# A change to a kernel

A Trainium2 kernel in Tile for eight cores. Each change is traced through the code before it is run; then its result is given, and at the end why.

## The inputs

From the reference program:

~~~python
D_MODEL = 1024
BATCH = 1
SEQ = 2048
DEPTH = 1
GLA_HEADS = 4
GLA_DK = 64
GLA_DV = 128
GLA_KEY_W = GLA_HEADS * GLA_DK
GLA_VAL_W = GLA_HEADS * GLA_DV
GLA_GATE_RANK = 16
GLA_GATE_NORMALIZER = 16.0
GLA_CHUNK = 64
POOL_GROUPS = 4
POOL_WINDOWS = (2, 4, 8, 16)
POOL_W = D_MODEL // 2
POOL_GW = POOL_W // POOL_GROUPS
IN_WIDTHS = (GLA_KEY_W, GLA_KEY_W, GLA_VAL_W, GLA_VAL_W, GLA_GATE_RANK, POOL_W, D_MODEL, D_MODEL)
D_IN = sum(IN_WIDTHS)
N_GROUPS = 4
EXPERTS_PER_GROUP = 8
N_EXPERTS = N_GROUPS * EXPERTS_PER_GROUP
TOP_K_IN_GROUP = 2
D_EXPERT = 256
MOE_BLOCK = 128
NORM_EPS = 1e-6
kernel_name = "hybrid_gla_pool_hmoe_block"
_drawn_inputs = setup_float32
def setup_float32(seed: int = 0) -> dict:
    key = jax.random.key(0)
    ks = jax.random.split(key, 24)
    L, D = DEPTH, D_MODEL
    nrm = lambda k, shape, s: jax.random.normal(k, shape, jnp.float32) * s
    return {
        "x": nrm(ks[0], (BATCH, SEQ, D), 1.0),
        "norm1_g": 1.0 + nrm(ks[1], (L, D), 0.05),
        "w_in": nrm(ks[2], (L, D, D_IN), D ** -0.5),
        "w_alpha_up": nrm(ks[3], (L, GLA_GATE_RANK, GLA_KEY_W), GLA_GATE_RANK ** -0.5),
        "b_alpha": nrm(ks[4], (L, GLA_KEY_W), 0.1),
        "gla_norm_g": 1.0 + nrm(ks[5], (L, GLA_VAL_W), 0.05),
        "w_gla_branch": nrm(ks[6], (L, GLA_VAL_W, D), GLA_VAL_W ** -0.5),
        "pool_w": nrm(ks[7], (L, POOL_GROUPS, POOL_GW, POOL_GW), POOL_GW ** -0.5),
        "pool_scale": 1.0 + nrm(ks[8], (L, POOL_W), 0.05),
        "w_pool_branch": nrm(ks[9], (L, POOL_W, D), POOL_W ** -0.5),
        "w_out": nrm(ks[10], (L, D, D), D ** -0.5),
        "norm2_g": 1.0 + nrm(ks[11], (L, D), 0.05),
        "w_router_group": nrm(ks[12], (L, D, N_GROUPS), D ** -0.5),
        "b_router_group": nrm(ks[13], (L, N_GROUPS), 0.01),
        "w_router_expert": nrm(ks[14], (L, N_GROUPS, D, EXPERTS_PER_GROUP), D ** -0.5),
        "b_router_expert": nrm(ks[15], (L, N_GROUPS, EXPERTS_PER_GROUP), 0.01),
        "w_exp_gate": nrm(ks[16], (L, N_EXPERTS, D, D_EXPERT), D ** -0.5),
        "w_exp_up": nrm(ks[17], (L, N_EXPERTS, D, D_EXPERT), D ** -0.5),
        "w_exp_down": nrm(ks[18], (L, N_EXPERTS, D_EXPERT, D), D_EXPERT ** -0.5),
        "norm_f_g": 1.0 + nrm(ks[19], (D,), 0.05),
    }
def setup_float32(seed=0):
    import zlib
    import numpy as np
    out = dict(_drawn_inputs(seed))
    spreads = {}
    factors = {'b_router_group': 6.509, 'b_router_expert': 4.598}
    for name, (base, spread) in spreads.items():
        noise = np.random.default_rng([zlib.crc32(name.encode()), seed]).standard_normal(out[name].shape)
        drawn = base * np.exp(spread * noise) if base else spread * noise
        out[name] = __import__('jax').numpy.asarray(drawn.astype(out[name].dtype))
    for name, factor in factors.items():
        out[name] = (out[name] * factor).astype(out[name].dtype)
    return out
def setup_inputs():
    return {k: jnp.asarray(v).astype(jnp.bfloat16) for k, v in setup_float32(0).items()}
~~~

## The kernel

This version passes the check below.

~~~python
import numpy as np
import ml_dtypes
import concourse.bass as bass
from concourse import mybir
from concourse.libnrt import PhysicalAddress, get_dma_mask_from_physical, logical_to_physical_core_id
BF = mybir.dt.bfloat16
F32 = mybir.dt.float32
U32 = mybir.dt.uint32
ACT = mybir.ActivationFunctionType
ALU = mybir.AluOpType
AX = mybir.AxisListType
T = 256
HALO = 16
D = 1024
EPS = 1e-6
CAP = 32
GROUPS = [list(range(8))]
AXES = ("core_a", "core_b", "hbm")
CQ, CK, CV, CR, CA, CU, CGG, CGP = 0, 256, 512, 1024, 1536, 1552, 2064, 3088
LNEXP, EXPTANH, SILU = "natural_log_exp_and_others", "exp_and_others", "silu_and_others"
def input_shard_spec():
    return {
        "x": (None, AXES, None),
        "w_exp_gate": (None, AXES, None, None),
        "w_exp_up": (None, AXES, None, None),
        "w_exp_down": (None, AXES, None, None),
    }
def _const_table():
    p = np.arange(128)
    ident = np.eye(128)
    causal = ((p[:, None] // 64) == (p[None, :] // 64)) & (p[:, None] <= p[None, :])
    tri = p[:, None] < p[None, :]
    ones = np.ones((128, 128))
    row = lambda a: np.broadcast_to(a[None], (128, a.size))
    t = np.concatenate([ident, causal, tri, ones, ones / 128.0, row(np.arange(1, 33)), row(np.arange(32)),
                        row(np.arange(32) // 8)], axis=1)
    return np.ascontiguousarray(t.astype(ml_dtypes.bfloat16))
C_ID, C_CAUSAL, C_TRI, C_ONES, C_MEAN, C_IOTA1, C_IOTA0, C_GIOTA, C_END = 0, 128, 256, 384, 512, 640, 672, 704, 736
def _core_table():
    rows = []
    for pid in range(8):
        m = np.zeros((8, 8))
        for c in range(8):
            for j in range(8):
                if c < j < pid:
                    m[c, j] = 1.0
        add = np.where(np.arange(8) < pid, 0.0, -1e30)
        sel = (np.arange(8) == pid - 1) * 1.0
        corr = np.ones((4, 16))
        if pid == 0:
            for g, w in enumerate((2, 4, 8, 16)):
                corr[g] = w / np.minimum(np.arange(16) + 1.0, w)
        rows.append(np.concatenate([m.ravel(), add, sel, corr.ravel()]))
    t = np.stack(rows)[:, None, :]
    return np.ascontiguousarray(np.broadcast_to(t, (8, 128, t.shape[-1])), dtype=np.float32)
K_M, K_ADD, K_SEL, K_CORR, K_END = 0, 64, 72, 80, 144
V_G1, V_BAL, V_GNG, V_PSC, V_G2, V_END = 0, 8, 10, 14, 18, 26
V_SPLIT = 10
class _Pinned:
    def __init__(self, tc, eng):
        self._tc, self._eng = tc, eng
    def __getattr__(self, name):
        f = getattr(self._eng, name)
        return lambda *a, **k: self._tc.keep_in_program_order(f(*a, **k))
def kernel(tc, ins, outs):
    nc = tc.nc
    v, g, sy = nc.vector, nc.gpsimd, nc.sync
    s, pe = _Pinned(tc, nc.scalar), _Pinned(tc, nc.tensor)
    sq = nc.scalar
    out = outs[0]
    ctab = nc.inline_tensor(_const_table())
    ktab = nc.inline_tensor(_core_table())
    from contextlib import ExitStack
    with ExitStack() as st:
        P = st.enter_context(tc.sbuf_pool(name="persist", bufs=1))
        BIG = st.enter_context(tc.sbuf_pool(name="big", bufs=1))
        PS = st.enter_context(tc.tile_pool(name="ps", bufs=8, space=bass.MemoryType.PSUM))
        def ps(dtype=F32, n=512):
            return PS.tile([128, n], dtype, name="ps", tag="ps")
        w_in = BIG.tile([128, 8, 4112], BF, name="w_in", offset=0)
        OB = 65792
        wgla = BIG.tile([128, 4, 1024], BF, name="wgla", offset=OB)
        wpool = BIG.tile([128, 4, 1024], BF, name="wpool", offset=OB + 8192)
        wout = BIG.tile([128, 8, 1024], BF, name="wout", offset=OB + 16384)
        cbf = P.tile([128, C_END], BF, name="cbf")
        kst = P.tile([128, K_END], F32, name="kst")
        xt = P.tile([128, 2, D], BF, name="xt")
        gfb = P.tile([128, D], BF, name="gfb")
        vrow = P.tile([V_SPLIT, 128], BF, name="vrow")
        vrow2 = P.tile([V_END - V_SPLIT, 128], BF, name="vrow2")
        vec = P.tile([128, V_END], F32, name="vec")
        wal = P.tile([16, 256], BF, name="wal")
        plw = P.tile([128, 4, 128], BF, name="plw")
        wrb = P.tile([128, 8, 36], BF, name="wrb")
        brb = P.tile([128, 36], BF, name="brb")
        mT = P.tile([128, 8, T], BF, name="mT")
        PA_cm = tc.sbuf_pool(name="pa", bufs=1)
        PA = PA_cm.__enter__()
        hT = PA.tile([128, 8, T], BF, name="hT")
        sg = PA.tile([128, 8, T], BF, name="sg")
        sp = PA.tile([128, 8, T], BF, name="sp")
        srecv = PA.tile([128, 8, 322], F32, name="srecv")
        win = ins["w_in"][0].rearrange("(k p) c -> p k c", p=128)
        x3d = ins["x"][0].rearrange("(i p) d -> i p d", p=128)
        def vload(q, tile_, nm, o, n):
            q.dma_start(out=tile_[o:o + n, :], in_=ins[nm][0].rearrange("(k p) -> k p", p=128))
        sy.dma_start(out=xt[:, 0], in_=x3d[0])
        sq.dma_start(out=cbf[:], in_=ctab[:, :])
        vload(sy, vrow, "norm1_g", V_G1, 8)
        sy.dma_start(out=xt[:, 1], in_=x3d[1])
        vload(sy, vrow, "b_alpha", V_BAL, 2)
        sy.dma_start(out=w_in[:, :, CA:CU], in_=win[:, :, CA:CU])
        sy.dma_start(out=wal[:], in_=ins["w_alpha_up"][0])
        sy.dma_start(out=w_in[:, :, CQ:CV], in_=win[:, :, CQ:CV])
        sy.dma_start(out=w_in[:, :, CV:CR], in_=win[:, :, CV:CR])
        sy.dma_start(out=w_in[:, :, CU:CGG], in_=win[:, :, CU:CGG])
        vload(sy, vrow2, "gla_norm_g", V_GNG - V_SPLIT, 4)
        vload(sy, vrow2, "pool_scale", V_PSC - V_SPLIT, 4)
        vload(sy, vrow2, "norm2_g", V_G2 - V_SPLIT, 8)
        sy.dma_start(out=w_in[:, :, CR:CA], in_=win[:, :, CR:CA])
        pid = sy.partition_id()
        sy.dma_start(out=kst[:], in_=ktab[bass.ds(pid, 1)].rearrange("o p n -> (o p) n"))
        for c in range(CGG, 4112, 512):
            sy.dma_start(out=w_in[:, :, c:c + 512], in_=win[:, :, c:c + 512])
        def late_loads(after):
            first = sy.dma_start(out=plw[:], in_=ins["pool_w"][0].rearrange("g c d -> c g d"))
            tc.add_manual_dep(first.ins, after.ins.name, mybir.DependencyInfo(mybir.DependencyClass.Sync, mybir.DependencyReason.DATA),
                              reason="exchange first")
            sy.dma_start(out=wpool[:], in_=ins["w_pool_branch"][0].rearrange("(k p) c -> p k c", p=128))
            sy.dma_start(out=wgla[:], in_=ins["w_gla_branch"][0].rearrange("(k p) c -> p k c", p=128))
            sy.dma_start(out=wout[:], in_=ins["w_out"][0].rearrange("(k p) c -> p k c", p=128))
            for gi in range(4):
                sy.dma_start(out=wrb[:, :, 8 * gi:8 * gi + 8],
                             in_=ins["w_router_expert"][0, gi].rearrange("(k p) e -> p k e", p=128))
            sy.dma_start(out=wrb[:, :, 32:36], in_=ins["w_router_group"][0].rearrange("(k p) e -> p k e", p=128))
            sy.dma_start(out=brb[:, 0:32],
                         in_=ins["b_router_expert"][0].rearrange("(o g) e -> o (g e)", o=1).broadcast_to([128, 32]))
            sy.dma_start(out=brb[:, 32:36], in_=ins["b_router_group"][0:1, :].broadcast_to([128, 4]))
            sy.dma_start(out=gfb[:], in_=ins["norm_f_g"].rearrange("(o d) -> o d", o=1).broadcast_to([128, D]))
        ident = cbf[:, C_ID:C_ID + 128]
        causal = cbf[:, C_CAUSAL:C_CAUSAL + 128]
        tri = cbf[:, C_TRI:C_TRI + 128]
        ones = cbf[:, C_ONES:C_ONES + 128]
        mean = cbf[:, C_MEAN:C_MEAN + 128]
        iota1 = cbf[:, C_IOTA1:C_IOTA1 + 32]
        iota0 = cbf[:, C_IOTA0:C_IOTA0 + 32]
        giota = cbf[:, C_GIOTA:C_GIOTA + 32]
        vc = lambda o: vec[:, o:o + 1]
        epsb = P.tile([128, 1], F32, name="epsb")
        reset = PA.tile([128, T], F32, name="reset")
        v.memset(epsb[:], EPS)
        g.memset(reset[:], 1.0)
        g.memset(reset[:, ::64], 0.0)
        qpad = PA.tile([128, 2, 2, T], BF, name="qpad")
        kpad = PA.tile([128, 4, 256], BF, name="kpad")
        g.memset(qpad[64:128, :, 0, :], 0.0)
        g.memset(qpad[0:64, :, 1, :], 0.0)
        g.memset(kpad[:], 0.0)
        def rstd_from(dst, ss, n):
            s.activation(dst, ss, ACT.Ln, scale=1.0 / n, bias=epsb[:dst.shape[0]])
            s.activation(dst, dst, ACT.Exp, scale=-0.5)
        s.preload_act_table_set(LNEXP)
        h0 = PA.tile([128, 2, D], BF, name="h0", tag="h0")
        junk = PA.tile([128, 2, D], BF, name="junk", tag="junk")
        ss1 = PA.tile([128, 2], F32, name="ss1")
        rs1 = PA.tile([128, 2], F32, name="rs1")
        s.activation(junk[:, 0], xt[:, 0], ACT.Square, accum_out=ss1[:, 0:1])
        v.scalar_tensor_tensor(junk[:, 1], xt[:, 1], 1.0, xt[:, 1], op0=ALU.mult, op1=ALU.mult, accum_out=ss1[:, 1:2])
        for i in range(2):
            rstd_from(rs1[:, i:i + 1], ss1[:, i:i + 1], D)
            v.tensor_scalar(h0[:, i], xt[:, i], rs1[:, i:i + 1], None, op0=ALU.mult)
        pvec = ps(BF, 1024)
        pe.transpose(pvec[:, 0:V_SPLIT], vrow[:], ident[:V_SPLIT, :V_SPLIT])
        v.tensor_copy(vec[:, 0:V_SPLIT], pvec[:, 0:V_SPLIT])
        for i in range(2):
            pt = ps(BF, 1024)
            for k in range(8):
                pe.transpose(pt[:, k * 128:(k + 1) * 128], h0[:, i, k * 128:(k + 1) * 128], ident)
            for q in range(2):
                if (i, q) == (1, 0):
                    for k in range(4):
                        s.activation(hT[:, k, 128:256], pt[:, k * 128:(k + 1) * 128], ACT.Copy, scale=vc(V_G1 + k))
                else:
                    v.tensor_tensor(hT[:, 4 * q:4 * q + 4, i * 128:(i + 1) * 128],
                                    pt[:, q * 512:(q + 1) * 512].rearrange("p (k t) -> p k t", k=4),
                                    vec[:, V_G1 + 4 * q:V_G1 + 4 * q + 4].unsqueeze(2).broadcast_to([128, 4, 128]), op=ALU.mult)
        def proj(dst, col, m=128):
            for k in range(8):
                pe.matmul(dst, lhsT=w_in[:, k, col:col + m], rhs=hT[:, k, :], start=k == 0, stop=k == 7)
        pal = ps()
        proj(pal[:16, 0:T], CA, m=16)
        alow = PA.tile([16, T], BF, name="alow")
        v.tensor_copy(alow[:], pal[:16, 0:T])
        pk = ps()
        proj(pk[:, 0:T], CK)
        pz = ps()
        for hp in range(2):
            pe.matmul(pz[:, hp * T:(hp + 1) * T], lhsT=wal[:, hp * 128:(hp + 1) * 128], rhs=alow[:], start=True, stop=True)
        proj(pk[:, T:2 * T], CK + 128)
        za = PA.tile([128, 2, T], F32, name="za", tag="f2k", bufs=5)
        zm = PA.tile([128, 2, T], F32, name="zm", tag="f2k", bufs=5)
        for hp in range(2):
            s.activation(za[:, hp, :], pz[:, hp * T:(hp + 1) * T], ACT.Abs, bias=vc(V_BAL + hp))
            v.tensor_scalar(zm[:, hp, :], pz[:, hp * T:(hp + 1) * T], vc(V_BAL + hp), 0.0, op0=ALU.add, op1=ALU.min)
        s.activation(za[:], za[:], ACT.Exp, scale=-1.0)
        s.activation(za[:], za[:], ACT.Ln, bias=1.0)
        v.tensor_tensor(zm[:], zm[:], za[:], op=ALU.subtract)
        bc = PA.tile([128, 2, T], F32, name="bc", tag="f2k", bufs=5)
        for hp in range(2):
            v.tensor_tensor_scan(bc[:, hp, :], reset[:], zm[:, hp, :], 0.0, op0=ALU.mult, op1=ALU.add)
        eb = PA.tile([128, 2, T], F32, name="eb", tag="f2k", bufs=5)
        enb = PA.tile([128, 2, T], F32, name="enb", tag="f2k", bufs=5)
        s.activation(enb[:], bc[:], ACT.Exp, scale=-1.0 / 16)
        s.activation(eb[:], bc[:], ACT.Exp, scale=1.0 / 16)
        dec = PA.tile([128, 2, 4], F32, name="dec")
        v.tensor_copy(dec[:], eb[:, :, 63::64])
        kdec = PA.tile([128, 2, T], BF, name="kdec")
        kend = PA.tile([128, 2, T], BF, name="kend")
        pq = ps()
        for hp in range(2):
            proj(pq[:, hp * T:(hp + 1) * T], CQ + hp * 128)
        v.tensor_tensor(kdec[:], pk[:].rearrange("p (h t) -> p h t", h=2), enb[:], op=ALU.mult)
        for hp in range(2):
            v.tensor_tensor(kend[:, hp, :].rearrange("p (n t) -> p n t", n=4),
                            kdec[:, hp, :].rearrange("p (n t) -> p n t", n=4),
                            dec[:, hp, :].unsqueeze(2).broadcast_to([128, 4, 64]), op=ALU.mult)
        pq3 = pq[:].rearrange("p (h t) -> p h t", h=2)
        vt = PA.tile([128, 2, 512], BF, name="vt")
        for i in range(2):
            pv = ps()
            for k in range(8):
                pe.matmul(pv[:], lhsT=hT[:, k, i * 128:(i + 1) * 128], rhs=w_in[:, k, CV:CR], start=k == 0, stop=k == 7)
            s.copy(vt[:, i, :], pv[:])
        N = HALO + T
        uu = PA.tile([128, 4, N], F32, name="uu")
        for a in range(2):
            pu = ps()
            for b in range(2):
                proj(pu[:, b * T:(b + 1) * T], CU + (2 * a + b) * 128)
            s.copy(uu[:, 2 * a:2 * a + 2, HALO:], pu[:].rearrange("p (b t) -> p b t", b=2))
        pvec = ps(BF, 1024)
        nv = V_END - V_SPLIT
        pe.transpose(pvec[:, 0:nv], vrow2[:], ident[:nv, :nv])
        s.copy(vec[:, V_SPLIT:], pvec[:, 0:nv])
        for i in range(2):
            pt = ps(BF, 1024)
            for hp in range(2):
                pe.transpose(pt[:, hp * 128:(hp + 1) * 128], kend[:, hp, i * 128:(i + 1) * 128], ident)
            s.copy(kpad[0:64, 2 * i, :], pt[0:64, 0:256])
            v.tensor_copy(kpad[64:128, 2 * i + 1, :], pt[64:128, 0:256])
        inc = PA.tile([128, 4, 2, 128], F32, name="inc")
        for n in range(4):
            pi = ps()
            for hp in range(2):
                pe.matmul(pi[:, hp * 256:(hp + 1) * 256], lhsT=kpad[:, n, hp * 128:(hp + 1) * 128],
                          rhs=vt[:, n // 2, hp * 256:(hp + 1) * 256], start=True, stop=True)
            pi3 = pi[:].rearrange("p (h x) -> p h x", h=2)
            s.copy(inc[0:64, n], pi3[0:64, :, 0:128])
            v.tensor_copy(inc[64:128, n], pi3[64:128, :, 128:256])
        spay = PA.tile([128, 322], F32, name="spay")
        t2 = PA.tile([128, 2, 128], F32, name="t2")
        t3 = PA.tile([128, 2, 128], F32, name="t3")
        g.tensor_copy(spay[:, 258:322].rearrange("p (a t) -> p a t", a=4), uu[:, :, T:N])
        v.tensor_reduce(spay[:, 256:258], bc[:, :, 63::64], axis=AX.X, op=ALU.add)
        for hp in range(2):
            v.scalar_tensor_tensor(t2[:, hp], inc[:, 0, hp], dec[:, hp, 1:2], inc[:, 1, hp], op0=ALU.mult, op1=ALU.add)
            v.scalar_tensor_tensor(t3[:, hp], t2[:, hp], dec[:, hp, 2:3], inc[:, 2, hp], op0=ALU.mult, op1=ALU.add)
            last = v.scalar_tensor_tensor(spay[:, hp * 128:(hp + 1) * 128], t3[:, hp], dec[:, hp, 3:4], inc[:, 3, hp],
                                          op0=ALU.mult, op1=ALU.add)
        with tc.collective(replica_groups=GROUPS, shared_outs=[srecv[:]], sems=1) as cc:
            n_ = cc.remote_dma_broadcast_einops(srecv[:], spay[:], remote_sem=cc.sems[0], repeat="R p f -> S p R f")
            cc.wait_inc(cc.sems[0], n_, acquire=[srecv[:]])
        late_loads(last)
        for c in range(2):
            a, b = 64 * c, 64 * c + 64
            v.scalar_tensor_tensor(qpad[a:b, :, c, :], pq3[a:b], 0.125, eb[a:b], op0=ALU.mult, op1=ALU.mult)
        dcum = PA.tile([128, 2, 4], F32, name="dcum")
        v.tensor_tensor(dcum[:, :, 2:3], dec[:, :, 0:1], dec[:, :, 1:2], op=ALU.mult)
        v.tensor_tensor(dcum[:, :, 3:4], dcum[:, :, 2:3], dec[:, :, 2:3], op=ALU.mult)
        scT = PA.tile([128, 2, 2, 2, 128], BF, name="scT")
        for i in range(2):
            for hp in range(2):
                psx = ps()
                pe.matmul(psx[:, 0:256].rearrange("p (c t) -> p c t", c=2), lhsT=kdec[:, hp, i * 128:(i + 1) * 128],
                          rhs=qpad[:, hp, :, i * 128:(i + 1) * 128], start=True, stop=True)
                v.tensor_tensor(scT[:, i, hp], psx[:, 0:256].rearrange("p (c t) -> p c t", c=2),
                                causal.unsqueeze(1).broadcast_to([128, 2, 128]), op=ALU.mult)
        s.preload_act_table_set(EXPTANH)
        rr = PA.tile([128, 4, T], BF, name="rr")
        th = PA.tile([128, 4, T], F32, name="th", tag="th")
        for a in range(2):
            pr = ps()
            for b in range(2):
                proj(pr[:, b * T:(b + 1) * T], CR + (2 * a + b) * 128)
            pr3 = pr[:].rearrange("p (b t) -> p b t", b=2)
            s.activation(th[:, 2 * a:2 * a + 2], pr3, ACT.Tanh, scale=0.5)
            v.scalar_tensor_tensor(rr[:, 2 * a:2 * a + 2], th[:, 2 * a:2 * a + 2], 1.0, pr3, op0=ALU.add, op1=ALU.mult)
        def gate(col, dst, a):
            pg = ps()
            for b in range(2):
                proj(pg[:, b * T:(b + 1) * T], col + (2 * a + b) * 128)
            s.activation(dst[:, 2 * a:2 * a + 2], pg[:].rearrange("p (b t) -> p b t", b=2), ACT.Tanh, scale=0.5)
        gate(CGG, sg, 0)
        gate(CGG, sg, 1)
        lw3 = PA.tile([128, 2, 8, 8], F32, name="lw3")
        lw = PA.tile([128, 2, 8], F32, name="lw")
        for hp in range(2):
            v.tensor_tensor(lw3[:, hp], kst[:, K_M:K_M + 64].rearrange("p (c j) -> p c j", c=8),
                            srecv[:, :, 256 + hp].unsqueeze(1).broadcast_to([128, 8, 8]), op=ALU.mult)
        v.tensor_reduce(lw[:], lw3[:], axis=AX.X, op=ALU.add)
        v.tensor_tensor(lw[:], lw[:], kst[:, K_ADD:K_ADD + 8].unsqueeze(1).broadcast_to([128, 2, 8]), op=ALU.add)
        s.activation(lw[:], lw[:], ACT.Exp, scale=1.0 / 16)
        S0 = PA.tile([128, 2, 128], F32, name="S0")
        Sb = PA.tile([128, 4, 2, 128], BF, name="Sb")
        for hp in range(2):
            f = slice(hp * 128, hp * 128 + 128)
            v.tensor_scalar(S0[:, hp], srecv[:, 0, f], lw[:, hp, 0:1], None, op0=ALU.mult)
            for c in range(1, 7):
                v.scalar_tensor_tensor(S0[:, hp], srecv[:, c, f], lw[:, hp, c:c + 1], S0[:, hp], op0=ALU.mult, op1=ALU.add)
            v.tensor_copy(Sb[:, 0, hp], S0[:, hp])
            v.scalar_tensor_tensor(Sb[:, 1, hp], S0[:, hp], dec[:, hp, 0:1], inc[:, 0, hp], op0=ALU.mult, op1=ALU.add)
            v.scalar_tensor_tensor(Sb[:, 2, hp], S0[:, hp], dcum[:, hp, 2:3], t2[:, hp], op0=ALU.mult, op1=ALU.add)
            v.scalar_tensor_tensor(Sb[:, 3, hp], S0[:, hp], dcum[:, hp, 3:4], t3[:, hp], op0=ALU.mult, op1=ALU.add)
        gate(CGG, sg, 2)
        gate(CGG, sg, 3)
        gate(CGP, sp, 0)
        oT = PA.tile([128, 4, T], BF, name="oT")
        o2 = PA.tile([128, 4, T], BF, name="o2", tag="junk")
        on = PA.tile([128, 4, T], F32, name="on", tag="th")
        ro = PA.tile([128, 4, T], F32, name="ro", tag="h0")
        pms = []
        for hp in range(2):
            po = ps()
            po3 = po[:].rearrange("p (c t) -> p c t", c=2)
            first = True
            for i in range(2):
                for c in range(2):
                    h = 2 * hp + c
                    pe.matmul(po3[:, c, i * 128:(i + 1) * 128], lhsT=vt[:, i, h * 128:(h + 1) * 128],
                              rhs=scT[:, i, hp, c, :], start=first, stop=False, skip_group_check=True)
                    first = False
            for n in range(4):
                pe.matmul(po3[:, :, n * 64:(n + 1) * 64], lhsT=Sb[:, n, hp], rhs=qpad[:, hp, :, n * 64:(n + 1) * 64],
                          start=False, stop=n == 3, skip_group_check=True)
            hs = slice(2 * hp, 2 * hp + 2)
            s.activation(o2[:, hs], po3, ACT.Square)
            for c in range(2):
                h = 2 * hp + c
                v.scalar_tensor_tensor(on[:, h], po3[:, c], vc(V_GNG + h), rr[:, h], op0=ALU.mult, op1=ALU.mult)
        hsel = PA.tile([128, 64, 8], F32, name="hsel", tag="f2k", bufs=5)
        v.tensor_tensor(hsel[:], srecv[:, :, 258:322].rearrange("p c x -> p x c"),
                        kst[:, K_SEL:K_SEL + 8].unsqueeze(1).broadcast_to([128, 64, 8]), op=ALU.mult)
        v.tensor_reduce(uu[:, :, 0:HALO], hsel[:].rearrange("p (a t) c -> p a t c", a=4), axis=AX.X, op=ALU.add)
        sA = PA.tile([128, 4, N], F32, name="sA")
        sB = PA.tile([128, 3, N], F32, name="sB")
        v.tensor_tensor(sA[:, :, 1:N], uu[:, :, 1:N], uu[:, :, 0:N - 1], op=ALU.add)
        v.tensor_tensor(sB[:, :, 3:N], sA[:, 1:4, 3:N], sA[:, 1:4, 1:N - 2], op=ALU.add)
        v.tensor_tensor(sA[:, 2:4, 7:N], sB[:, 1:3, 7:N], sB[:, 1:3, 3:N - 4], op=ALU.add)
        v.tensor_tensor(sB[:, 2:3, 15:N], sA[:, 3:4, 15:N], sA[:, 3:4, 7:N - 8], op=ALU.add)
        dT = PA.tile([128, 4, T], BF, name="dT")
        for gi, (src, w) in enumerate(((sA[:, 0], 2), (sB[:, 0], 4), (sA[:, 2], 8), (sB[:, 2], 16))):
            g.tensor_tensor(src[:, HALO:2 * HALO], src[:, HALO:2 * HALO],
                            kst[:, K_CORR + 16 * gi:K_CORR + 16 * gi + 16], op=ALU.mult)
            v.scalar_tensor_tensor(dT[:, gi], src[:, HALO:N], 1.0 / w, uu[:, gi, HALO:N], op0=ALU.mult, op1=ALU.subtract)
        mix = PA.tile([128, 4, T], BF, name="mix")
        gate(CGP, sp, 1)
        gate(CGP, sp, 2)
        for a in range(2):
            pm = ps()
            for b in range(2):
                gi = 2 * a + b
                pe.matmul(pm[:, b * T:(b + 1) * T], lhsT=plw[:, gi, :], rhs=dT[:, gi, :], start=True, stop=True)
            v.tensor_tensor(mix[:, 2 * a:2 * a + 2], pm[:].rearrange("p (b t) -> p b t", b=2),
                            vec[:, V_PSC + 2 * a:V_PSC + 2 * a + 2].unsqueeze(2).broadcast_to([128, 2, T]), op=ALU.mult)
        gate(CGP, sp, 3)
        for hp in range(2):
            pm_ = ps()
            pe.matmul(pm_[:], lhsT=mean, rhs=o2[:, 2 * hp:2 * hp + 2].rearrange("p c t -> p (c t)"), start=True, stop=True)
            pms.append(pm_)
        s.preload_act_table_set(LNEXP)
        for hp in range(2):
            hs = slice(2 * hp, 2 * hp + 2)
            s.activation(ro[:, hs], pms[hp][:].rearrange("p (c t) -> p c t", c=2), ACT.Ln, bias=epsb[:])
            s.activation(ro[:, hs], ro[:, hs], ACT.Exp, scale=-0.5)
            v.scalar_tensor_tensor(oT[:, hs], on[:, hs], 0.5, ro[:, hs], op0=ALU.mult, op1=ALU.mult)
        m1 = PA.tile([128, 8, T], F32, name="m1")
        for a in range(4):
            pyp = ps()
            for b in range(2):
                d0 = (2 * a + b) * 128
                for k in range(4):
                    pe.matmul(pyp[:, b * T:(b + 1) * T], lhsT=wpool[:, k, d0:d0 + 128], rhs=mix[:, k, :], start=k == 0, stop=k == 3)
            ds = slice(2 * a, 2 * a + 2)
            v.scalar_tensor_tensor(m1[:, ds], sp[:, ds], 1.0, pyp[:].rearrange("p (b t) -> p b t", b=2), op0=ALU.add, op1=ALU.mult)
        for a in range(4):
            pyg = ps()
            for b in range(2):
                d0 = (2 * a + b) * 128
                for k in range(4):
                    pe.matmul(pyg[:, b * T:(b + 1) * T], lhsT=wgla[:, k, d0:d0 + 128], rhs=oT[:, k, :], start=k == 0, stop=k == 3)
            ds = slice(2 * a, 2 * a + 2)
            m2 = PA.tile([128, 2, T], F32, name="m2", tag="f2k", bufs=5)
            v.scalar_tensor_tensor(m2[:], sg[:, ds], 1.0, pyg[:].rearrange("p (b t) -> p b t", b=2), op0=ALU.add, op1=ALU.mult)
            (v if a % 2 else g).tensor_tensor(mT[:, ds], m1[:, ds], m2[:], op=ALU.add)
        PA_cm.__exit__(None, None, None)
        PC = st.enter_context(tc.sbuf_pool(name="pc", bufs=1, reuse_waits="tile"))
        wg, wu, wd = [], [], []
        for j in range(4):
            o = j * 12288
            wg.append(BIG.tile([128, 8, 256], BF, name=f"wg{j}", offset=o))
            wu.append(BIG.tile([128, 8, 256], BF, name=f"wu{j}", offset=o + 4096))
            wd.append(BIG.tile([128, 2, 1024], BF, name=f"wd{j}", offset=o + 8192))
            sy.dma_start(out=wg[j][:], in_=ins["w_exp_gate"][0, j].rearrange("(k p) f -> p k f", p=128))
            sy.dma_start(out=wu[j][:], in_=ins["w_exp_up"][0, j].rearrange("(k p) f -> p k f", p=128))
            sy.dma_start(out=wd[j][:], in_=ins["w_exp_down"][0, j].rearrange("(k p) f -> p k f", p=128))
        yr = BIG.tile([128, 4, 2, D], BF, name="yr", offset=49152)
        recv = BIG.tile([128, 4, 8, 256], BF, name="recv", offset=OB)
        yb = BIG.tile([128, 4, 2, D], BF, name="yb", offset=OB + 16384)
        R = lambda name, shape, dt=F32: PC.tile([128] + shape, dt, name=name)
        x2 = R("x2", [2, D])
        h2b = PC.tile([128, 2, D], BF, name="h2b", tag="h2b")
        x2T = R("x2T", [2, 2, 8, 128], BF)
        xhl = R("xhl", [2, 2, D], BF)
        jk2 = R("jk2", [D], BF)
        rs2 = R("rs2", [2])
        L = R("L", [2, 40])
        wr, wrh, br = R("wr", [8, 36]), R("wrh", [2, 8, 36], BF), R("br", [36])
        g.memset(L[:, :, 36:40], -1e30)
        v.tensor_tensor(wr[:], wrb[:], vec[:, V_G2:V_G2 + 8].unsqueeze(2).broadcast_to([128, 8, 36]), op=ALU.mult)
        v.tensor_copy(wrh[:, 0], wr[:])
        v.tensor_tensor(wrh[:, 1], wr[:], wrh[:, 0], op=ALU.subtract)
        g.tensor_copy(br[:], brb[:])
        NP = 4
        ss2 = R("ss2", [2, NP])
        pieces = {0: ((0, 512), (512, 512)), 1: ((0, 512), (512, 256), (768, 256))}
        plog = {}
        def outproj(i, q):
            o, n = pieces[i][q]
            px = ps()
            for k in range(8):
                pe.matmul(px[:, 0:n], lhsT=mT[:, k, i * 128:(i + 1) * 128], rhs=wout[:, k, o:o + n], start=k == 0, stop=k == 7)
            f = slice(o, o + n)
            v.scalar_tensor_tensor(xhl[:, i, 0, f], px[:, 0:n], 0.5, xt[:, i, f], op0=ALU.mult, op1=ALU.add)
            v.scalar_tensor_tensor(x2[:, i, f], px[:, 0:n], 0.5, xt[:, i, f], op0=ALU.mult, op1=ALU.add)
            (v if i else g).tensor_tensor(xhl[:, i, 1, f], x2[:, i, f], xhl[:, i, 0, f], op=ALU.subtract)
            s.activation(jk2[:, f], x2[:, i, f], ACT.Square, accum_out=ss2[:, i, q:q + 1])
        def trans(i, q, hl):
            o, n = pieces[i][q]
            k0, kn = o // 128, n // 128
            pt = ps(BF, 1024)
            for kk in range(kn):
                pe.transpose(pt[:, kk * 128:(kk + 1) * 128], xhl[:, i, hl, (k0 + kk) * 128:(k0 + kk + 1) * 128], ident)
            (v.tensor_copy if hl else s.copy)(x2T[:, i, hl, k0:k0 + kn], pt[:, 0:n].rearrange("p (k t) -> p k t", k=kn))
        def raw_logits(i, q, hl):
            if i not in plog:
                plog[i] = ps()
            o, n = pieces[i][q]
            for k in range(o // 128, (o + n) // 128):
                for wq in ((0,) if hl else (0, 1)):
                    pe.matmul(plog[i][:, 0:36], lhsT=x2T[:, i, hl, k], rhs=wrh[:, wq, k], start=(k, hl, wq) == (0, 0, 0),
                              stop=(k, hl) == (7, 1))
        def rstd2(i):
            n = len(pieces[i])
            v.tensor_reduce(rs2[:, i:i + 1], ss2[:, i, 0:n], axis=AX.X, op=ALU.add)
            rstd_from(rs2[:, i:i + 1], rs2[:, i:i + 1], D)
            s.activation(h2b[:, i], x2[:, i], ACT.Copy, scale=rs2[:, i:i + 1])
        mx, mi, mf = R("mx", [2, 2, 8]), R("mi", [2, 2, 8], U32), R("mf", [2, 2, 2])
        pen, em = R("pen", [2, 32]), R("em", [2, 32])
        M1, M2, M, W = R("M1", [2, 32], BF), R("M2", [2, 32], BF), R("M", [2, 32], BF), R("W", [2, 32])
        Q = R("Q", [2, 32], BF)
        def choose(i):
            v.scalar_tensor_tensor(L[:, i, 0:36], plog[i][:, 0:36], rs2[:, i:i + 1], br[:], op0=ALU.mult, op1=ALU.add)
            v.max(mx[:, i, 0], L[:, i, 32:40])
            v.max_index(mi[:, i, 0], mx[:, i, 0], L[:, i, 32:40])
            v.tensor_copy(mf[:, i, 0], mi[:, i, 0, 0:2])
            v.tensor_scalar(pen[:, i], giota, mf[:, i, 0, 0:1], -1e30, op0=ALU.not_equal, op1=ALU.mult)
            v.tensor_tensor(em[:, i], L[:, i, 0:32], pen[:, i], op=ALU.add)
            v.max(mx[:, i, 1], em[:, i])
            v.max_index(mi[:, i, 1], mx[:, i, 1], em[:, i])
            v.tensor_copy(mf[:, i, 1], mi[:, i, 1, 0:2])
            v.tensor_scalar(M1[:, i], iota0, mf[:, i, 1, 0:1], None, op0=ALU.is_equal)
            v.scalar_tensor_tensor(M[:, i], iota0, mf[:, i, 1, 1:2], M1[:, i], op0=ALU.is_equal, op1=ALU.add)
        def position(i):
            pp = ps()
            if i == 0:
                pe.matmul(pp[:, 0:32], lhsT=tri, rhs=M[:, 0], start=True, stop=True)
            else:
                pe.matmul(pp[:, 0:32], lhsT=ones, rhs=M[:, 0], start=True, stop=False)
                pe.matmul(pp[:, 0:32], lhsT=tri, rhs=M[:, 1], start=False, stop=True)
            v.scalar_tensor_tensor(Q[:, i], pp[:, 0:32], 1.0, M[:, i], op0=ALU.add, op1=ALU.mult)
        oh = R("oh", [2, 4, 256], BF)
        ohw = R("ohw", [2, 4, 256], BF)
        wct = R("wct", [4, 2, 2, 128], BF)
        def one_hot(i, j):
            v.tensor_tensor(oh[:, i, j].rearrange("p (h c a) -> p h c a", h=2, c=8),
                            Q[:, i, j::4].unsqueeze(1).unsqueeze(3).broadcast_to([128, 2, 8, 16]),
                            iota1.rearrange("p (h a) -> p h a", h=2).unsqueeze(2).broadcast_to([128, 2, 8, 16]),
                            op=ALU.is_equal)
        outproj(0, 0)
        outproj(0, 1)
        trans(0, 0, 0)
        outproj(1, 0)
        trans(0, 0, 1)
        trans(0, 1, 0)
        trans(0, 1, 1)
        outproj(1, 1)
        rstd2(0)
        for q, hl in ((0, 0), (0, 1), (1, 0), (1, 1)):
            raw_logits(0, q, hl)
        choose(0)
        trans(1, 0, 0)
        trans(1, 0, 1)
        outproj(1, 2)
        trans(1, 1, 0)
        trans(1, 1, 1)
        raw_logits(1, 0, 0)
        raw_logits(1, 0, 1)
        trans(1, 2, 0)
        rstd2(1)
        raw_logits(1, 1, 0)
        raw_logits(1, 1, 1)
        trans(1, 2, 1)
        raw_logits(1, 2, 0)
        raw_logits(1, 2, 1)
        choose(1)
        position(0)
        for j in range(4):
            one_hot(0, j)
        position(1)
        send = [PC.tile([128, 8, 8, 32], BF, name=f"send{j}") for j in range(4)]
        cc_cm = tc.collective(replica_groups=GROUPS, shared_outs=[recv[:], yr[:]], sems=8)
        cc = cc_cm.__enter__()
        for j in range(4):
            one_hot(1, j)
            for q in range(4):
                pd = ps()
                for kk in range(2):
                    k = 2 * q + kk
                    for i in range(2):
                        pe.matmul(pd[:, kk * 256:(kk + 1) * 256], lhsT=h2b[:, i, k * 128:(k + 1) * 128], rhs=oh[:, i, j],
                                  start=i == 0, stop=i == 1)
                for kk in range(2):
                    k = 2 * q + kk
                    src = pd[:, kk * 256:(kk + 1) * 256].rearrange("p (h c a) -> p c h a", h=2, c=8)
                    dst = send[j][:, :, k, :].rearrange("p c (h a) -> p c h a", h=2)
                    if kk:
                        s.activation(dst, src, ACT.Copy, scale=vc(V_G2 + k))
                    else:
                        v.tensor_scalar(dst, src, vc(V_G2 + k), None, op0=ALU.mult)
            n_ = cc.remote_dma_broadcast_einops(recv[:, j], send[j][:].rearrange("p c k a -> p c (k a)"),
                                                remote_sem=cc.sems[j], rearrange="R p S f -> S p R f")
            cc.wait_inc(cc.sems[j], n_, acquire=[recv[:, j]])
        ng, gd, gsum = R("ng", [2]), R("gd", [2, 4]), R("gsum", [2])
        dv, wt, den = R("dv", [2]), R("wt", [2, 2]), R("den", [2])
        v.tensor_scalar(ng[:], mx[:, :, 0, 0], -1.0, None, op0=ALU.mult)
        for i in range(2):
            s.activation(gd[:, i], L[:, i, 32:36], ACT.Exp, bias=ng[:, i:i + 1], accum_out=gsum[:, i:i + 1])
        v.tensor_tensor(dv[:], mx[:, :, 1, 1], mx[:, :, 1, 0], op=ALU.subtract)
        s.activation(dv[:], dv[:], ACT.Exp)
        s.preload_act_table_set(SILU)
        v.scalar_tensor_tensor(den[:], dv[:], 1.0, gsum[:], op0=ALU.add, op1=ALU.mult)
        v.reciprocal(wt[:, :, 0], den[:])
        v.tensor_tensor(wt[:, :, 1], wt[:, :, 0], dv[:], op=ALU.mult)
        v.tensor_tensor(M2[:], M[:], M1[:], op=ALU.subtract)
        for i in range(2):
            v.tensor_scalar(W[:, i], M1[:, i], wt[:, i, 0:1], None, op0=ALU.mult)
            v.scalar_tensor_tensor(W[:, i], M2[:, i], wt[:, i, 1:2], W[:, i], op0=ALU.mult, op1=ALU.add)
        for j in range(4):
            for i in range(2):
                g.tensor_tensor(ohw[:, i, j].rearrange("p (h c a) -> p h c a", h=2, c=8),
                                oh[:, i, j].rearrange("p (h c a) -> p h c a", h=2, c=8),
                                W[:, i, j::4].unsqueeze(1).unsqueeze(3).broadcast_to([128, 2, 8, 16]), op=ALU.mult)
        def weights_T(j):
            pt = ps(BF, 1024)
            for h in range(2):
                for i in range(2):
                    pe.transpose(pt[:, (2 * h + i) * 128:(2 * h + i + 1) * 128], ohw[:, i, j, h * 128:(h + 1) * 128], ident)
            v.tensor_copy(wct[:, j], pt[:, 0:512].rearrange("p (h i t) -> p h i t", h=2, i=2))
        acs = {}
        def gate_up(j):
            pg, pu = ps(), ps()
            rj = recv[:, j].rearrange("p r (k h a) -> p k h r a", k=8, h=2)
            for (pp_, w_) in ((pg, wg[j]), (pu, wu[j])):
                for f in range(2):
                    for k in range(8):
                        pe.matmul(pp_[:, f * 256:(f + 1) * 256].rearrange("p (h r a) -> p h r a", h=2, r=8),
                                  lhsT=w_[:, k, f * 128:(f + 1) * 128], rhs=rj[:, k], start=k == 0, stop=k == 7)
            sl = PC.tile([128, 512], F32, name="sl", bufs=2)
            ac = PC.tile([128, 2, 256], BF, name="ac", bufs=2)
            s.activation(sl[:], pg[:], ACT.Silu)
            v.tensor_tensor(ac[:].rearrange("p f x -> p (f x)"), sl[:], pu[:], op=ALU.mult)
            acs[j] = ac
        def down(j):
            ac = acs[j]
            for h in range(2):
                for c in range(2):
                    py = ps()
                    for f in range(2):
                        pe.matmul(py[:], lhsT=ac[:, f, h * 128:(h + 1) * 128], rhs=wd[j][:, f, c * 512:(c + 1) * 512],
                                  start=f == 0, stop=f == 1)
                    (s.copy if c else v.tensor_copy)(yb[:, j, h, c * 512:(c + 1) * 512], py[:])
            n_ = cc.remote_dma_broadcast_einops(yr[:, j].rearrange("p h d -> p (h d)"), yb[:, j].rearrange("p h d -> p (h d)"),
                                                remote_sem=cc.sems[4 + j], rearrange="R (S a) f -> S (R a) f")
            cc.wait_inc(cc.sems[4 + j], n_, acquire=[yr[:, j]])
        gate_up(0)
        gate_up(1)
        down(0)
        gate_up(2)
        down(1)
        weights_T(0)
        weights_T(1)
        gate_up(3)
        down(2)
        weights_T(2)
        weights_T(3)
        down(3)
        s.preload_act_table_set(LNEXP)
        cc_cm.__exit__(None, None, None)
        stage = BIG.tile([128, 8, 2, D], BF, name="stage", offset=0)
        x3 = R("x3", [2, D])
        ss3, rs3 = R("ss3", [2, 2]), R("rs3", [2])
        fo = PC.tile([128, 2, D], BF, name="fo", tag="h2b")
        pcs = {}
        def combine(i, c, js):
            if (i, c) not in pcs:
                pcs[i, c] = ps()
            for j in js:
                for h in range(2):
                    pe.matmul(pcs[i, c][:], lhsT=wct[:, j, h, i], rhs=yr[:, j, h, c * 512:(c + 1) * 512],
                              start=(j, h) == (0, 0), stop=(j, h) == (3, 1))
        for i in range(2):
            for c in range(2):
                combine(i, c, (0, 1, 2))
        vp = _Pinned(tc, v)
        with tc.collective(replica_groups=GROUPS, shared_outs=[stage[:]], sems=4) as c3:
            for i in range(2):
                for c in range(2):
                    combine(i, c, (3,))
            for i in range(2):
                for c in range(2):
                    f = slice(c * 512, (c + 1) * 512)
                    vp.tensor_tensor(x3[:, i, f], pcs[i, c][:], x2[:, i, f], op=ALU.add)
                    s.activation(jk2[:, f], x3[:, i, f], ACT.Square, accum_out=ss3[:, i, c:c + 1])
                vp.tensor_tensor(x3[:, i, 0:512], x3[:, i, 0:512], gfb[:, 0:512], op=ALU.mult)
                vp.tensor_tensor(rs3[:, i:i + 1], ss3[:, i, 0:1], ss3[:, i, 1:2], op=ALU.add)
                rstd_from(rs3[:, i:i + 1], rs3[:, i:i + 1], D)
                vp.tensor_tensor(x3[:, i, 512:], x3[:, i, 512:], gfb[:, 512:], op=ALU.mult)
                s.activation(fo[:, i, 0:512], x3[:, i, 0:512], ACT.Copy, scale=rs3[:, i:i + 1])
                vp.tensor_scalar(fo[:, i, 512:], x3[:, i, 512:], rs3[:, i:i + 1], None, op0=ALU.mult)
            rows = out[0].rearrange("(r i p) d -> i p r d", r=8, i=2)
            for arm in tc.SwitchCoreId([mybir.EngineType.Pool, mybir.EngineType.SP], n=128):
                base, r = arm.logical - arm.logical % 8, arm.logical % 8
                root = logical_to_physical_core_id(base, arm.node_id_4)
                pa = PhysicalAddress.from_phys(root, node_id=arm.node_id_4)
                mask_of = lambda phys: get_dma_mask_from_physical(phys, root)
                if r:
                    for i in range(2):
                        c3.remote_dma(stage[:, r, i], fo[:, i], remote_sem=c3.sems[i + 2 * (r >= 4)], pid=pa.pnc, routing_id=pa.rid,
                                      dma_engine_mask=mask_of(int(arm) % 128))
                    continue
                c3.wait_entry_barrier(synchronizes=[stage[:]])
                for step in ((0, None), (0, 0), (1, None), (0, 1), (1, 0), (1, 1)):
                    i, far = step
                    if far is None:
                        sy.dma_start(out=rows[i][:, 0], in_=fo[:, i])
                        continue
                    rs = range(4, 8) if far else range(1, 4)
                    total = sum(bin(mask_of(logical_to_physical_core_id(base + q, arm.node_id_4))).count("1") for q in rs)
                    part = stage[:, rs[0]:rs[-1] + 1, i]
                    c3.wait_inc(c3.sems[i + 2 * far], total, acquire=[part])
                    sy.dma_start(out=rows[i][:, rs[0]:rs[-1] + 1], in_=part)
~~~

## The check

Each version is built for the chip and then run in the instruction-level simulator with its race detector on. The run must end, and the outputs must be finite and agree with the reference within bounds. A version can fail by a data race, a semaphore race, a deadlock, NaN or inf, wrong values, a read of memory that it has not written, or a refusal by the build. The simulator fills memory that was never written with NaN and refuses most reads of bytes that still belong to an earlier tile. Tile gives a tile its slot at its first write; tiles of one tag take their slots in the order in which the code first writes them, while other ready work may be reordered; a deadlock over slots is found when the kernel is built. The race detector takes semaphore waits and drains, with what follows from them, as order. Queue order serves between TensorE's matmuls and transposes, except in the row-tile case below; on another engine it does not order a compute instruction's write after an earlier compute instruction's read, whatever the distance. It also counts as data races, when nothing orders them, two engines on one PSUM bank and 32-partition quadrant, reads included; two matmuls from different row tiles of one tiling mode into one bank and quadrant; and two Pool instructions in which different Q7 cores both read or both write the same 16 partitions, the cores being counted from each operand's start partition. A wait on an engine's compute instruction covers its earlier compute instructions. Most reads of SBUF or PSUM bytes last written under another tensor's name are refused, padding included.

## Change 1, to the kernel above

~~~diff
--- before.py
+++ after.py
@@ -21,9 +21,6 @@
 def input_shard_spec():
     return {
         "x": (None, AXES, None),
-        "w_exp_gate": (None, AXES, None, None),
-        "w_exp_up": (None, AXES, None, None),
-        "w_exp_down": (None, AXES, None, None),
     }
 def _const_table():
     p = np.arange(128)
@@ -404,23 +401,24 @@
             (v if a % 2 else g).tensor_tensor(mT[:, ds], m1[:, ds], m2[:], op=ALU.add)
         PA_cm.__exit__(None, None, None)
         PC = st.enter_context(tc.sbuf_pool(name="pc", bufs=1, reuse_waits="tile"))
+        def expert_load(dst, nm, e):
+            sy.dma_start(out=dst, in_=ins[nm][0][bass.ds(e, 1)].rearrange("o (k p) f -> p (o k) f", p=128))
         wg, wu, wd = [], [], []
         for j in range(4):
             o = j * 12288
             wg.append(BIG.tile([128, 8, 256], BF, name=f"wg{j}", offset=o))
             wu.append(BIG.tile([128, 8, 256], BF, name=f"wu{j}", offset=o + 4096))
             wd.append(BIG.tile([128, 2, 1024], BF, name=f"wd{j}", offset=o + 8192))
-            sy.dma_start(out=wg[j][:], in_=ins["w_exp_gate"][0, j].rearrange("(k p) f -> p k f", p=128))
-            sy.dma_start(out=wu[j][:], in_=ins["w_exp_up"][0, j].rearrange("(k p) f -> p k f", p=128))
-            sy.dma_start(out=wd[j][:], in_=ins["w_exp_down"][0, j].rearrange("(k p) f -> p k f", p=128))
+            for nm, dst in (("w_exp_gate", wg[j][:]), ("w_exp_up", wu[j][:]), ("w_exp_down", wd[j][:])):
+                expert_load(dst, nm, pid * 4 + j)
         yr = BIG.tile([128, 4, 2, D], BF, name="yr", offset=49152)
         recv = BIG.tile([128, 4, 8, 256], BF, name="recv", offset=OB)
         yb = BIG.tile([128, 4, 2, D], BF, name="yb", offset=OB + 16384)
         R = lambda name, shape, dt=F32: PC.tile([128] + shape, dt, name=name)
         x2 = R("x2", [2, D])
         h2b = PC.tile([128, 2, D], BF, name="h2b", tag="h2b")
-        x2T = R("x2T", [2, 2, 8, 128], BF)
-        xhl = R("xhl", [2, 2, D], BF)
+        x2T = PC.tile([128, 2, 2, 8, 128], BF, name="x2T", tag="x2T")
+        xhl = PC.tile([128, 2, 2, D], BF, name="xhl", tag="xhl")
         jk2 = R("jk2", [D], BF)
         rs2 = R("rs2", [2])
         L = R("L", [2, 40])
@@ -527,6 +525,9 @@
         for j in range(4):
             one_hot(0, j)
         position(1)
+        pcn = ps()
+        for i in range(2):
+            pe.matmul(pcn[:, 0:32], lhsT=ones, rhs=M[:, i], start=i == 0, stop=i == 1)
         send = [PC.tile([128, 8, 8, 32], BF, name=f"send{j}") for j in range(4)]
         cc_cm = tc.collective(replica_groups=GROUPS, shared_outs=[recv[:], yr[:]], sems=8)
         cc = cc_cm.__enter__()
@@ -570,6 +571,90 @@
                 g.tensor_tensor(ohw[:, i, j].rearrange("p (h c a) -> p h c a", h=2, c=8),
                                 oh[:, i, j].rearrange("p (h c a) -> p h c a", h=2, c=8),
                                 W[:, i, j::4].unsqueeze(1).unsqueeze(3).broadcast_to([128, 2, 8, 16]), op=ALU.mult)
+        I32 = mybir.dt.int32
+        cntf, cmx, cmi, top = R("cntf", [32]), R("cmx", [8]), R("cmi", [8], U32), R("top", [1])
+        flags, eqm = R("flags", [2], I32), R("eqm", [32])
+        oho, ohwo, qs, wsel = R("oho", [2, CAP], BF), R("ohwo", [2, CAP], BF), R("qs", [2]), R("wsel", [2])
+        ojk = R("ojk", [32])
+        v.tensor_copy(cntf[:], pcn[:, 0:32])
+        v.max(cmx[:], cntf[:])
+        v.max_index(cmi[:], cmx[:], cntf[:])
+        v.tensor_copy(flags[:, 0:1], cmx[:, 0:1])
+        v.tensor_scalar(flags[:, 1:2], cmx[:, 0:1], float(CAP), cmx[:, 1:2], op0=ALU.subtract, op1=ALU.max)
+        v.tensor_copy(top[:], cmi[:, 0:1])
+        v.tensor_scalar(eqm[:], iota0, top[:], None, op0=ALU.is_equal)
+        for i in range(2):
+            v.scalar_tensor_tensor(ojk[:], Q[:, i], 1.0, eqm[:], op0=ALU.mult, op1=ALU.mult, accum_out=qs[:, i:i + 1])
+            v.scalar_tensor_tensor(ojk[:], W[:, i], 1.0, eqm[:], op0=ALU.mult, op1=ALU.mult, accum_out=wsel[:, i:i + 1])
+            v.tensor_scalar(oho[:, i], iota1, float(CAP), qs[:, i:i + 1], op0=ALU.add, op1=ALU.is_equal)
+            v.tensor_scalar(ohwo[:, i], oho[:, i], wsel[:, i:i + 1], None, op0=ALU.mult)
+        ogu = PC.tile([128, 2, 8, 256], BF, name="ogu", tag="x2T")
+        og, ou, od = ogu[:, 0], ogu[:, 1], R("od", [2, 1024], BF)[:]
+        e_top = nc.values_load(cmi[0:1, 0:1], engines=[mybir.EngineType.SP], min_val=0, max_val=31)
+        for nm, dst in (("w_exp_gate", og), ("w_exp_up", ou), ("w_exp_down", od)):
+            expert_load(dst, nm, e_top)
+        over = nc.values_load(flags[0:1, 0:1], min_val=0, max_val=2 * T)
+        more = nc.values_load(flags[0:1, 1:2], min_val=0, max_val=2 * T)
+        def swiglu(dst, wg_, wu_, rhs, n, pg, pu):
+            for pp_, w_ in ((pg, wg_), (pu, wu_)):
+                for f in range(2):
+                    for k in range(8):
+                        nc.tensor.matmul(pp_[:, f * n:(f + 1) * n], lhsT=w_[:, k, f * 128:(f + 1) * 128], rhs=rhs[:, k, :],
+                                         start=k == 0, stop=k == 7)
+            nc.scalar.activation(osl[:, 0:2 * n], pg[:, 0:2 * n], ACT.Silu)
+            v.tensor_tensor(dst, osl[:, 0:2 * n], pu[:, 0:2 * n], op=ALU.mult)
+        osl = R("osl", [512])
+        def overflow(pcs):
+            wcto = PC.tile([CAP, 2, 128], BF, name="wcto")
+            ox, oac1, oy = R("ox", [8, CAP], BF), R("oac1", [2, CAP], BF), PC.tile([CAP, D], BF, name="oy")
+            with tc.If(over > CAP):
+                pt, b1, b2, b3 = ps(BF, 1024), ps(), ps(), ps()
+                for i in range(2):
+                    nc.tensor.transpose(pt[0:CAP, i * 128:(i + 1) * 128], ohwo[:, i], ident)
+                nc.scalar.copy(wcto[:].rearrange("a i t -> a (i t)"), pt[0:CAP, 0:256])
+                for k in range(8):
+                    for i in range(2):
+                        nc.tensor.matmul(b1[:, k * CAP:(k + 1) * CAP], lhsT=h2b[:, i, k * 128:(k + 1) * 128], rhs=oho[:, i],
+                                         start=i == 0, stop=i == 1)
+                v.tensor_tensor(ox[:], b1[:, 0:8 * CAP].rearrange("p (k a) -> p k a", k=8),
+                                vec[:, V_G2:V_G2 + 8].unsqueeze(2).broadcast_to([128, 8, CAP]), op=ALU.mult)
+                swiglu(oac1[:].rearrange("p f x -> p (f x)"), og, ou, ox, CAP, b2, b3)
+                for c in range(2):
+                    py = b2 if c else b1
+                    for f in range(2):
+                        nc.tensor.matmul(py[0:CAP, :], lhsT=oac1[:, f, :], rhs=od[:, f, c * 512:(c + 1) * 512], start=f == 0, stop=f == 1)
+                    (nc.scalar.copy if c else v.tensor_copy)(oy[:, c * 512:(c + 1) * 512], py[0:CAP, :])
+                for i in range(2):
+                    for c in range(2):
+                        nc.tensor.matmul(pcs[i, c][:], lhsT=wcto[:, i, :], rhs=oy[:, c * 512:(c + 1) * 512], start=False, stop=False,
+                                         skip_group_check=True)
+                with tc.If(more > CAP):
+                    cap2, Wov, left = R("cap2", [32]), R("Wov", [2, 32]), R("left", [32], I32)
+                    hTo, oac, ow = R("hTo", [8, T], BF), R("oac", [2, T], BF), R("ow", [2])
+                    v.tensor_scalar(cap2[:], eqm[:], float(CAP), CAP + 0.5, op0=ALU.mult, op1=ALU.add)
+                    v.tensor_tensor(left[:], cntf[:], cap2[:], op=ALU.is_gt)
+                    for i in range(2):
+                        v.tensor_tensor(Wov[:, i], Q[:, i], cap2[:], op=ALU.is_gt)
+                        v.tensor_tensor(Wov[:, i], Wov[:, i], W[:, i], op=ALU.mult)
+                        for k in range(8):
+                            nc.tensor.transpose(pt[:, k * 128:(k + 1) * 128], h2b[:, i, k * 128:(k + 1) * 128], ident)
+                        v.tensor_tensor(hTo[:, :, i * 128:(i + 1) * 128], pt[:].rearrange("p (k t) -> p k t", k=8),
+                                        vec[:, V_G2:V_G2 + 8].unsqueeze(2).broadcast_to([128, 8, 128]), op=ALU.mult)
+                    with tc.For_i(0, 32) as e:
+                        n_e = nc.values_load(left[0:1, bass.ds(e, 1)], min_val=0, max_val=1)
+                        with tc.If(n_e > 0):
+                            for nm, dst in (("w_exp_gate", og), ("w_exp_up", ou), ("w_exp_down", od)):
+                                expert_load(dst, nm, e)
+                            v.tensor_copy(ow[:].unsqueeze(2), Wov[:, :, bass.ds(e, 1)])
+                            swiglu(oac[:].rearrange("p f x -> p (f x)"), og, ou, hTo, T, b2, b3)
+                            for i in range(2):
+                                for c in range(2):
+                                    py = (b1, b2)[c]
+                                    for f in range(2):
+                                        nc.tensor.matmul(py[:], lhsT=oac[:, f, i * 128:(i + 1) * 128], rhs=od[:, f, c * 512:(c + 1) * 512],
+                                                         start=f == 0, stop=f == 1)
+                                    xs = x2[:, i, c * 512:(c + 1) * 512]
+                                    v.scalar_tensor_tensor(xs, py[:], ow[:, i:i + 1], xs, op0=ALU.mult, op1=ALU.add)
         def weights_T(j):
             pt = ps(BF, 1024)
             for h in range(2):
@@ -617,7 +702,7 @@
         s.preload_act_table_set(LNEXP)
         cc_cm.__exit__(None, None, None)
         stage = BIG.tile([128, 8, 2, D], BF, name="stage", offset=0)
-        x3 = R("x3", [2, D])
+        x3 = PC.tile([128, 2, D], F32, name="x3", tag="xhl")
         ss3, rs3 = R("ss3", [2, 2]), R("rs3", [2])
         fo = PC.tile([128, 2, D], BF, name="fo", tag="h2b")
         pcs = {}
@@ -627,10 +712,11 @@
             for j in js:
                 for h in range(2):
                     pe.matmul(pcs[i, c][:], lhsT=wct[:, j, h, i], rhs=yr[:, j, h, c * 512:(c + 1) * 512],
-                              start=(j, h) == (0, 0), stop=(j, h) == (3, 1))
+                              start=(j, h) == (0, 0), stop=(j, h) == (3, 1), skip_group_check=True)
         for i in range(2):
             for c in range(2):
                 combine(i, c, (0, 1, 2))
+        overflow(pcs)
         vp = _Pinned(tc, v)
         with tc.collective(replica_groups=GROUPS, shared_outs=[stage[:]], sems=4) as c3:
             for i in range(2):
~~~

### Trace

1. The diff in order.
   - `input_shard_spec`: the three expert weights become whole on every core.
   - `expert_load`: SP DMAs with a run-time index, into `wg/wu/wd[j]`.
   - `x2T` and `xhl` get explicit tags.
   - `pcn`: one more PSUM tile on tag "ps", two matmuls.
   - New block: `cntf, cmx, cmi, flags, top, eqm, qs, wsel, oho, ohwo`; `ogu` on tag x2T; `od`; three register loads; `swiglu`, `osl`, `overflow`.
   - `x3` moves to tag xhl.
   - `combine` gains `skip_group_check=True`.
   - `overflow(pcs)` sits between the partial combine and the last collective.

2. Does each core still load its own experts? Formerly axis 1 of 32 was split in eight, with local index j. Now the index is `pid * 4 + j`: core 0 takes 0..3, core 3 takes 12..15, core 7 takes 28..31. The one-hot uses `Q[:, i, j::4]` with c as the core, which is expert 4c+j. `x` is split over the same axes, while `ktab[bass.ds(pid, 1)]` supplies the masks and `j == pid - 1` halo source, so pid is already the shard's rank. The largest slice is [31,32), in bounds.

3. Shapes of `expert_load`. `[1,1024,256]` under `"o (k p) f -> p (o k) f"` gives [128,8,256]. The down weight `[1,256,1024]` gives [128,2,1024], matching `wd[j]` and `od`. The DMA's partition is dim 0 on the SBUF side and the last dim is contiguous. The values `pid` and `e_top` live on SP, which issues the load.

4. Tags. `x2T` is 2·2·8·128·2 = 8192 bytes; `ogu` is 2·8·256·2 = 8192. `xhl` is 8192; `x3` is 2·1024·4 = 8192. Can the later tile overwrite live data? `x2T` is last read by `raw_logits(1, 2, 1)`, `xhl` by `trans(1, 2, 1)`. Both precede the later tiles' first writes (`expert_load(dst, nm, e_top)` and the `x3` add), and neither old name is used after. Tile puts the release waits in.

5. Space. BIG ends at 65792+16384+16384 = 98560 bytes. The persistent pool is near 15 KiB. PC had about 77 KB with `x3`; it loses 8192 by sharing and gains `od` 4096, `osl` 2048, `hTo` 4096, `oy` 2048, `oac` 1024 and about 3 KB of small tiles. The sum is near 200 KB against about 208 KiB usable, so the margin exceeds 5 KiB.

6. PSUM slots: can `pcn` stall the dispatch? It is written after `position(1)` and read by `v.tensor_copy(cntf[:], pcn[:, 0:32])`, textually after 16 `pd` tiles. That read needs only `pcn`, and `v` is not pinned, so it can go early; otherwise the `pd` tiles still turn over on the remaining slots. At the end, four `pcs` banks are open and `overflow` takes `pt, b1, b2, b3`: 4+4 = 8 = `bufs`. The `py` tiles of `down(3)` are evacuated by copies that need no later tile. No cycle appears.

7. Counts. `ones`ᵀ·M[:,0] + `ones`ᵀ·M[:,1] gives every partition the 32 counts. `v.max` writes eight values, `max_index` the eight indices, so `cmx[:,0:1]`, `cmx[:,1:2]` and `cmi[:,0:1]` are written. `flags[:,0]` is the top count; `flags[:,1]` is max(top−32, second), never negative. The column is at most 256, under `max_val=2 * T` = 512; `cmi` is within 0..31. `top` converts the unsigned index to float, exact.

8. Operands of the new Vector lines. The `flags` line takes an immediate and one [P,1] fp32 scalar; `oho` likewise. `ojk` is written four times on one engine: is that write-after-write unordered? Tile tracks accesses per tile and emits the waits. `accum_out` goes to fp32 `qs` and `wsel`, each column written before `oho[:, i]` and `ohwo[:, i]` read it. No new instruction runs on GpSimd, so its PSUM prohibition is untouched.

9. Register loads. `over` and `more` are loaded on every engine. Could an engine wait on its own later work? Their chain is `pcn`, `cntf`, `cmx`, `flags`, whose producers on PE stand before the loads. SP waits for `cmi`, then issues three loads; earlier SP loads of `wg` already stand before, and output stores come later. This closes.

10. Inside `If(over > CAP)`, for a top count of, say, 40. Q of 33..40 matches `iota1 + 32` in `oho`. `b1` gets 8·32 = 256 columns, each k a closed pair, so a later `start` clears only finished sums' bits. `swiglu` with n=32 fills 64 columns of `b2` and `b3`. `py` reuses `b1` after `ox` read it, and `b2` after `Silu` read it; Tile orders by tile. `wcto` and `oy` both lie on partitions 0..31, and their products go to `pcs` with `start=False`.

11. Does that addition survive? Each `pcs` bank had its `start` at (j,h) = (0,0); bits stay set, as the Trainium skill's PSUM page describes for flags without `first_mm`, so the overflow adds, then `combine(i, c, (3,))` adds. The 32-row matmuls are all on row tile 0, and the full-array ones are another mode, so no two row tiles of one mode meet in a bank.

12. The nested branch: `cap2` is 64.5 for the top expert and 32.5 otherwise. `left` marks counts above that; trips e = 0, 15, 31 read `left[0:1, e]`, load whole experts in bounds, and add `ow`·py into `x2`, which the final add reads. Columns of `Wov` are zero for tokens already served. Correct.

13. Is a branch taken? Mean load per expert is 256·2/32 = 16, and the earlier version, which drops positions above 32, passes; counts above 32 are therefore probably absent or few. If skipped, `pcs` and `x2` keep the old values, and nothing after the branch reads a tile written only within it.

14. Activation tables: the branch uses `Silu` after `preload_act_table_set(LNEXP)`, and `rstd_from` follows. The Trainium skill's ScalarE page says a compiler pass places a load before every activation that needs one, per block; no printed line contradicts that for the branch.

15. `h2b` is read inside the branch, and `fo` shares its tag; `fo` is first written after, so its slot waits. `ogu` and `od` persist through `overflow`, with no later tenant.

16. Weighing: no certain fault was found. The riskiest new access is the overflow matmul into the open `pcs` banks, closed by `start=False` and eight banks exactly. Residual risk lies with the builder's handling of nested control flow and run-time indices. The forecast is a pass.

Verdict before the run: it passes the check (chance of passing: 73 in 100).

### Result

The version passed the check.

## Why change 1 passed

A near version deadlocked:

~~~text
concourse.bass_interp.DeadlockException: Deadlock detected!
Tile ps_1647 (needed by I-1636, BassTileConditionalBlock from kernel.py::633) is waiting for a slot of tag 'ps' (without tag= or offset=, a tile's tag is its name) of pool 'ps' (bufs=8); only 4 of that tag's slots are held (by ps_1533, ps_1540, ps_1547, ps_1554), but this control-flow block can't start until as many are free as its body uses.
If the tiles on a line above must be live at the same time, raise bufs= for their tag or give some of them another tag.
Core 0, ins I-2398, BassTileRelease from test.py::544 deadlocked waiting for instruction I-1734, InstActivation from kernel.py::605 to complete in instruction I-2398
[cut]
~~~

From that version to this one:

~~~diff
--- before.py
+++ after.py
@@ -596,6 +596,5 @@
         over = nc.values_load(flags[0:1, 0:1], min_val=0, max_val=2 * T)
         more = nc.values_load(flags[0:1, 1:2], min_val=0, max_val=2 * T)
-        def swiglu(dst, wg_, wu_, rhs, n):
-            pg, pu = ps(), ps()
+        def swiglu(dst, wg_, wu_, rhs, n, pg, pu):
             for pp_, w_ in ((pg, wg_), (pu, wu_)):
                 for f in range(2):
@@ -610,18 +609,17 @@
             ox, oac1, oy = R("ox", [8, CAP], BF), R("oac1", [2, CAP], BF), PC.tile([CAP, D], BF, name="oy")
             with tc.If(over > CAP):
-                pt = ps(BF, 1024)
+                pt, b1, b2, b3 = ps(BF, 1024), ps(), ps(), ps()
                 for i in range(2):
                     nc.tensor.transpose(pt[0:CAP, i * 128:(i + 1) * 128], ohwo[:, i], ident)
                 nc.scalar.copy(wcto[:].rearrange("a i t -> a (i t)"), pt[0:CAP, 0:256])
-                pd = ps()
                 for k in range(8):
                     for i in range(2):
-                        nc.tensor.matmul(pd[:, k * CAP:(k + 1) * CAP], lhsT=h2b[:, i, k * 128:(k + 1) * 128], rhs=oho[:, i],
+                        nc.tensor.matmul(b1[:, k * CAP:(k + 1) * CAP], lhsT=h2b[:, i, k * 128:(k + 1) * 128], rhs=oho[:, i],
                                          start=i == 0, stop=i == 1)
-                v.tensor_tensor(ox[:], pd[:, 0:8 * CAP].rearrange("p (k a) -> p k a", k=8),
+                v.tensor_tensor(ox[:], b1[:, 0:8 * CAP].rearrange("p (k a) -> p k a", k=8),
                                 vec[:, V_G2:V_G2 + 8].unsqueeze(2).broadcast_to([128, 8, CAP]), op=ALU.mult)
-                swiglu(oac1[:].rearrange("p f x -> p (f x)"), og, ou, ox, CAP)
+                swiglu(oac1[:].rearrange("p f x -> p (f x)"), og, ou, ox, CAP, b2, b3)
                 for c in range(2):
-                    py = ps()
+                    py = b2 if c else b1
                     for f in range(2):
                         nc.tensor.matmul(py[0:CAP, :], lhsT=oac1[:, f, :], rhs=od[:, f, c * 512:(c + 1) * 512], start=f == 0, stop=f == 1)
@@ -639,5 +637,4 @@
                         v.tensor_tensor(Wov[:, i], Q[:, i], cap2[:], op=ALU.is_gt)
                         v.tensor_tensor(Wov[:, i], Wov[:, i], W[:, i], op=ALU.mult)
-                        pt = ps(BF, 1024)
                         for k in range(8):
                             nc.tensor.transpose(pt[:, k * 128:(k + 1) * 128], h2b[:, i, k * 128:(k + 1) * 128], ident)
@@ -650,8 +647,8 @@
                                 expert_load(dst, nm, e)
                             v.tensor_copy(ow[:].unsqueeze(2), Wov[:, :, bass.ds(e, 1)])
-                            swiglu(oac[:].rearrange("p f x -> p (f x)"), og, ou, hTo, T)
+                            swiglu(oac[:].rearrange("p f x -> p (f x)"), og, ou, hTo, T, b2, b3)
                             for i in range(2):
                                 for c in range(2):
-                                    py = ps()
+                                    py = (b1, b2)[c]
                                     for f in range(2):
                                         nc.tensor.matmul(py[:], lhsT=oac[:, f, i * 128:(i + 1) * 128], rhs=od[:, f, c * 512:(c + 1) * 512],
~~~

The tightest place is the bank count at `overflow(pcs)`. Four `pcs` tiles of tag "ps" are open there: `combine(i, c, (0, 1, 2))` has started them, and they are finished and read only after the block. So at most 4 of `bufs=8` slots can be free when `with tc.If(over > CAP):` starts, and likewise when the nested `with tc.If(more > CAP):` starts.

The deciding rule comes from the message, for the block that it names: "this control-flow block can't start until as many are free as its body uses". For the block that the message names, recycling inside the body evidently does not bring the demand down to 4.

The near version drew `pt`, `pd`, a `pg, pu` pair per `swiglu` call, and a new `py` per use: 6 `ps()` calls in the outer arm, and 2 + 2 + 4 = 8 more in the nested part. Its message names 4 held slots, `ps_1533` to `ps_1554`, which fit the four `pcs`, the only tiles of the tag kept open across the block. It also names a `BassTileConditionalBlock` at line 633. By the line numbers of the diff that is `with tc.If(more > CAP):`, so the block that never gets its slots is the nested one, with 8 draws against 4 free slots. The message does not report the outer arm's own 6 draws. The block waits for `pcs` to be released, and `pcs` waits for work behind the block.

Here `pt, b1, b2, b3 = ps(BF, 1024), ps(), ps(), ps()` is the whole demand. `swiglu` takes `pg, pu` as arguments, `py` is `b1` or `b2`, and the nested code reuses `pt`. 4 + 4 = 8.

Whether either arm was taken in the run is not shown.

On a chip. No chip run of this version is shown, and a pass in the simulator leaves that open.

The trace in hindsight. The forecast was right. Step 6 decided it: four open `pcs` banks and "4+4 = 8 = `bufs`", recounted as right. It summed the banks without naming the rule, as the near version's message puts it, that the block "can't start until as many are free as its body uses". No step that the result turns on proves false, but steps 8 and 9 contradict each other. Step 13 rests on a guess about expert counts, step 14 on a compiler pass whose work is not printed, and step 8's "No new instruction runs on GpSimd" on the default engines of `values_load`, also not printed; step 9 assumes every engine, which includes GpSimd, so the two cannot both hold as written. The pass settles the space sum of step 5 and the tag sharing of step 4 for the checker. It does not show that the arithmetic of steps 10 to 12 was executed.

To carry over. When a `tc.If` body that draws PSUM tiles is placed while accumulators stay open across it, the safe count takes every tile the body draws, nested blocks included, as needed at once, and adds the open ones against `bufs`. The runs do not show how much recycling a body may rely on beyond that.
